# A change to a kernel

A Trainium2 kernel in Tile. Each change is traced through the code before it is run; then its result is given, and at the end why.

## The inputs

From the reference program:

~~~python
D_MODEL = 1024
BATCH = 1
SEQ = 128
DEPTH = 4
DEC_BATCH = 1
DEC_SEQ = 512
PAST_LEN = 128
GRID_W = 64
N_MIXERS = 4
N_DA = (DEPTH + 3) // 4
N_NA = (DEPTH + 2) // 4
N_GQ = (DEPTH + 1) // 4
N_HY = DEPTH // 4
Q_BLOCK = 128
D_FF = 4 * D_MODEL
DA_DH = 64
DA_HEADS = D_MODEL // (2 * DA_DH)
NA_DH = 64
NA_HEADS = D_MODEL // NA_DH
NA_WIN_ROWS = 8
NA_WIN_COLS = 16
GQ_DH = 64
GQ_HEADS = D_MODEL // GQ_DH
GQ_KV_HEADS = 4
GQ_GROUP = GQ_HEADS // GQ_KV_HEADS
HY_ORDER = 2
HY_SHORT = 3
HY_BANDS = 16
HY_EMB = 1 + 2 * HY_BANDS
HY_FFN = 64
HY_DECAY_MIN = 3.07
HY_DECAY_MAX = 15.35
ROPE_BASE = 10000.0
LN_EPS = 1e-5
RMS_EPS = 1e-6
DN_ALPHA = (2 * DEPTH) ** 0.25
DN_BETA = (8 * DEPTH) ** -0.25
NEG_INF = -1e30
kernel_name = "hybrid_diffusion_trunk_step"
_first_inputs = setup_inputs
_narrow_inputs = setup_inputs
~~~

The reference program's inputs, by name, type and shape:

~~~text
x_prompt: float32 [1, 128, 1024]
x_sample: float32 [1, 512, 1024]
c: float32 [1, 1024]
cache_da_k: float32 [1, 1, 128, 8, 128]
cache_da_v: float32 [1, 1, 128, 8, 128]
cache_na_k: float32 [1, 1, 128, 16, 64]
cache_na_v: float32 [1, 1, 128, 16, 64]
cache_gq_k: float32 [1, 1, 128, 4, 64]
cache_gq_v: float32 [1, 1, 128, 4, 64]
c_ctx: float32 [1024]
ada_w: float32 [4, 1024, 6144]
ada_b: float32 [4, 6144]
ln_g: float32 [4, 2, 1024]
ln_b: float32 [4, 2, 1024]
mlp_w1: float32 [4, 1024, 4096]
mlp_w2: float32 [4, 4096, 1024]
da_w_qkv: float32 [1, 1024, 3072]
da_w_o: float32 [1, 1024, 1024]
da_lambda: float32 [1, 4, 64]
da_subln_g: float32 [1, 128]
na_w_qkv: float32 [1, 1024, 3072]
na_w_o: float32 [1, 1024, 1024]
na_rel_bias: float32 [1, 16, 15, 31]
gq_w_qkv: float32 [1, 1024, 1536]
gq_w_o: float32 [1, 1024, 1024]
gq_q_norm: float32 [1, 64]
gq_k_norm: float32 [1, 64]
hy_w_in: float32 [1, 1024, 3072]
hy_short_w: float32 [1, 3, 3072]
hy_short_b: float32 [1, 3072]
hy_ffn_w1: float32 [1, 33, 64]
hy_ffn_b1: float32 [1, 64]
hy_ffn_w2: float32 [1, 64, 64]
hy_ffn_b2: float32 [1, 64]
hy_ffn_freq: float32 [1, 64]
hy_ffn_w3: float32 [1, 64, 4096]
hy_log_decay: float32 [1, 4096]
hy_filter_bias: float32 [1, 2, 1024]
hy_w_o: float32 [1, 1024, 1024]
~~~

## The kernel

This version passes the check below. Parts that the changes do not touch are left out, as marked.

~~~python
import math
from contextlib import ExitStack
import numpy as np
import concourse.bass as bass
import concourse.tile as tile
from concourse import mybir
from concourse._compat import with_exitstack
F32 = mybir.dt.float32
F32R = mybir.dt.float32r
AF = mybir.ActivationFunctionType
ALU = mybir.AluOpType
AX = mybir.AxisListType
PSUM = bass.MemoryType.PSUM
P = 128
D = 1024
KD = D // P
CTX = 128
LAT = 512
TOK = CTX + LAT
NT = TOK // P
HALF = TOK // 2
DFF = 4096
GRID_W = 64
ROWS = LAT // GRID_W
# ... lines 25 to 31 left out
LSZ = KD * TOK
# ... lines 33 to 40 left out
def pair_dims():
    lo = np.concatenate([np.arange(0, 16), np.arange(32, 48)])
    return lo, lo + 16
def pair_cols(base_a, base_b):
    lo, hi = pair_dims()
# ... lines 46 to 55 left out
def rope_angles():
# ... lines 57 to 60 left out
    col = (t % GRID_W).astype(np.float32)[None, :] * inv[:, None]
    return np.concatenate([row, col], 0).astype(np.float32)
def shape_constants():
# ... lines 64 to 74 left out
    head = (np.arange(P) // 32) % 2
    c["hmask"] = np.stack([np.where(head == 0, 0.125, 0.0), np.where(head == 1, 0.125, 0.0)], 1).astype(np.float32)
    c["hones"] = (head[:, None] == head[None, :]).astype(np.float32)
    qc = np.arange(P) // ROWS
    masks = []
    for b, lo in ((0, 0), (1, -8), (3, -16)):
        kc = lo + np.arange(2 * P) // ROWS
# ... lines 82 to 93 left out
    pos = np.zeros((P, NT), np.float32)
# ... lines 95 to 109 left out
def hy_times():
    e, cp, r = np.meshgrid(np.arange(2), np.arange(GRID_W // 2), np.arange(ROWS), indexing="ij")
    return (r * GRID_W + 2 * cp + e).reshape(4, P)
def dft_tables(t):
# ... lines 114 to 116 left out
    fwd = np.stack([np.cos(arg), np.sin(arg)], 2)
# ... lines 118 to 126 left out
def prepare(inp):
# ... lines 128 to 141 left out
    for nm, wq, cf in (("da", g["da_w_qkv"][0], da_cols), ("na", g["na_w_qkv"][0], na_cols)):
# ... lines 143 to 148 left out
    for nm, wo in (("da", g["da_w_o"][0]), ("na", g["na_w_o"][0]), ("gq", g["gq_w_o"][0]), ("hy", g["hy_w_o"][0])):
# ... lines 150 to 156 left out
    for nm in ("da", "na", "gq"):
# ... lines 158 to 160 left out
    kc = np.arange(3 * P) // ROWS - 16
    rk = np.arange(3 * P) % ROWS
    qc, rq = np.arange(P) // ROWS, np.arange(P) % ROWS
# ... lines 164 to 166 left out
    both = pair_cols(0, 64) % 64
# ... lines 168 to 183 left out
def finish(r):
    y = r["y"]
    out = [y[:CTX][None], y[CTX:][lat_inverse()][None]]
    for nm, cf, n in (("da", da_cols, 8), ("na", na_cols, 8), ("gq", lambda i: pair_cols(128 * i, 128 * i + 64), 2)):
        k = np.empty((P, n * P), np.float32)
        for j in range(n):
            k[:, cf(j)] = r[nm + "_ks"][j].T
        shp = {"da": (1, 1, P, 8, 128), "na": (1, 1, P, 16, 64), "gq": (1, 1, P, 4, 64)}[nm]
        out.append(k.reshape(shp))
        out.append(r[nm + "_vs"].reshape(shp))
    return tuple(out)
class Trunk:
    HL = 5
    RAW = 3
    NS = 16
    def __init__(self, ctx, tc, a, outs, layers):
        self.ctx, self.tc, self.nc, self.a, self.o, self.layers = ctx, tc, tc.nc, a, outs, layers
        e = ctx.enter_context
        self.base = e(tc.tile_pool(name="base", bufs=1))
        self.psum = e(tc.tile_pool(name="psum", bufs=1, space=PSUM))
        self.dram = e(tc.tile_pool(name="dram", bufs=1, space=bass.MemoryType.DRAM))
# ... lines 205 to 209 left out
        self.pending = None
        self.tn = 0
    def L(self, dt, name):
        return self.base.tile([P, LSZ], dt, tag="L", bufs=5, name=name)
    def S(self, dt, name, n=640):
        self.tn += 1
        return self.base.tile([P, n], dt, tag="S", bufs=self.NS, name=f"{name}{self.tn}")
    def small(self, n, name):
        self.tn += 1
        return self.base.tile([P, n], F32, tag="small", bufs=12, name=f"{name}{self.tn}")
    def scratch(self, n, name, bufs=2):
        self.tn += 1
        return self.scr.tile([P, n], F32, tag=name, bufs=bufs, name=f"{name}{self.tn}")
    def b1(self, shape, name):
        self.tn += 1
        return self.psum.tile(shape, F32, tag="b1", bufs=4, name=f"{name}{self.tn}")
    def b2(self, shape, name):
        self.tn += 1
        return self.psum.tile(shape, F32, tag="b2", bufs=2, name=f"{name}{self.tn}")
    def weight_order(self):
        out = []
        for l in self.layers:
            if l in (0, 1):
                nm = "da" if l == 0 else "na"
# ... lines 234 to 237 left out
            elif l == 2:
                nm = "gq"
                out += [("gq_v", 0), ("gq_v", 1)] + [("gq_qk", i) for i in range(10)]
            else:
                nm = "hy"
# ... lines 243 to 276 left out
    def mm3(self, ps, w, x, start, stop):
        mm = self.nc.tensor.matmul
        mm(ps, w[0], x[0], start=start, stop=False)
        mm(ps, w[0], x[1], start=False, stop=False)
        mm(ps, w[1], x[0], start=False, stop=stop)
# ... lines 282 to 288 left out
    def setup(self):
# ... lines 290 to 307 left out
        self.gs = b.tile([P, KD, 2], F32, name="gs")
        self.bs = b.tile([P, KD, 2], F32, name="bs")
# ... lines 310 to 320 left out
    def ada_gen(self, l, ahead):
        nc = self.nc
        steps = 3 * (KD + 1)
        bufs = [self.ada_load(l, i) for i in range(ahead)]
        ps = None
        for step in range(steps):
# ... lines 327 to 338 left out
            if k == KD:
                row = self.S(F32, "adarow", 512)
                nc.scalar.copy(row, ps)
                pt = self.b1([P, 4, P], "adat")
# ... lines 343 to 355 left out
            yield
    def load_gates(self, l, which):
        self.gate = []
        for s in range(2):
            for h in range(2):
                t = self.S(F32, "gate", 512)
                self.nc.sync.dma_start(t, self.gate_d[l, which, s:s + 1, h * 512:(h + 1) * 512].to_broadcast([P, 512]))
                self.gate.append(t)
    def load_ln(self, l, j, last=False):
        self.lng, self.lnb = [], []
        for h in range(2):
            for nm, dst in (("ln_g", self.lng), ("ln_b", self.lnb)):
                t = self.S(F32, nm, 512)
                self.nc.sync.dma_start(t, self.a[nm][l, j:j + 1, h * 512:(h + 1) * 512].to_broadcast([P, 512]))
                if not last:
                    self.nc.gpsimd.tensor_scalar(out=t, in0=t, scalar1=ALPHA, scalar2=None, op0=ALU.mult)
                dst.append(t)
    def residual(self, ps, t, q):
# ... lines 374 to 383 stand in the diff
        sc, sh = self.modt[ln % 2][:, base + 1], self.modt[ln % 2][:, base]
        g = self.lnt[:, l, j, 0, :].unsqueeze(2).to_broadcast([P, KD, 2])
        b = self.lnt[:, l, j, 1, :].unsqueeze(2).to_broadcast([P, KD, 2])
        nc.vector.scalar_tensor_tensor(out=self.gs, in0=sc, scalar=1.0, in1=g, op0=ALU.add, op1=ALU.mult)
        nc.vector.scalar_tensor_tensor(out=self.bs, in0=sc, scalar=1.0, in1=b, op0=ALU.add, op1=ALU.mult)
        nc.vector.tensor_add(self.bs, self.bs, sh)
    def new_h(self):
        self.hh = self.L(F32R, f"hh{self.tn}").rearrange("p (k t) -> p k t", k=KD)
        self.hl = self.L(F32R, f"hl_{self.tn}").rearrange("p (k t) -> p k t", k=KD)
    def ln_norm(self, t):
        nc = self.nc
        r = self.r[:, t]
        st = self.small(12, "st").rearrange("p (a b) -> p a b", a=2)
        for h in range(2):
            nc.vector.bn_stats(st[:, h], r[:, h * 512:(h + 1) * 512])
        mv = self.small(2, "mv")
        nc.vector.bn_aggr(mv, st)
        rs = self.small(2, "rs")
        nc.scalar.activation(rs[:, 0:1], mv[:, 1:2], AF.Sqrt, bias=self.eps[:, 0:1], scale=1.0)
# ... lines 403 to 409 stand in the diff
        pss = [self.b1([P, 4, P], "lnt") for _ in range(2)]
# ... lines 411 to 427 stand in the diff
            r = self.r[:, t, h * 512:(h + 1) * 512]
            nc.vector.tensor_mul(r, r, self.lng[h])
            nc.vector.tensor_add(r, r, self.lnb[h])
        nc.sync.dma_start(self.o["y"][t * P:(t + 1) * P, :], self.r[:, t])
    def flush(self):
        p, self.pending = self.pending, None
        if p:
            p()
    def sublayer_end(self, l, j, group, last=False):
        if not last:
            self.modulation(l, j)
# ... lines 439 to 452 stand in the diff
            ps = self.b1([P, 256], "wo")
            c = slice(t * P, (t + 1) * P)
            for kh in range(2):
                u = units[q, kh]
                for kk in range(4):
                    k = 4 * kh + kk
                    f = slice(kk * 256, (kk + 1) * 256)
                    self.mm3(ps, (oth[:, k, c], otl[:, k, c]), (u[:, 0, f], u[:, 1, f]), k == 0, k == KD - 1)
            self.residual(ps, t, q)
        split(0)
        self.load_gates(l, 0)
        for q in range(2):
            for kh in range(2):
                units[q, kh] = self.wget((nm + "_o", 2 * q + kh))
            for t in range(NT):
                if q == 0 and t + 1 < NT:
                    split(t + 1)
                group(t, q)
        self.load_ln(l, 0)
        for q in (2, 3):
            for kh in range(2):
                units[q, kh] = self.wget((nm + "_o", 2 * q + kh), ahead=1)
        self.sublayer_end(l, 0, lambda t, i: group(t, 2 + i))
    def mlp(self, l, nxt, last):
        nc = self.nc
        ada = self.ada_gen(nxt, 1) if nxt is not None else iter(())
        ff = {}
        done = [0, 0]
        def ada_step():
            done[0] += 1
            while done[1] < 27 * done[0] / 58:
                done[1] += 1
                next(ada, None)
        def evac(u, half_ps, f):
# ... lines 487 to 489 left out
            hi, lo = ff[u // 4][:, 0, u % 4], ff[u // 4][:, 1, u % 4]
# ... lines 491 to 499 left out
        def w1_first(u0):
            ts = [self.wget(("w1", l, u0))]
            pss = [self.b2([P, 2, 512], "w1")]
# ... lines 503 to 515 left out
        def w2_group(u, ch, q, t):
            ps = self.b1([P, 256], "w2")
            c = slice(t * P, (t + 1) * P)
            for kk in range(4):
                f = slice(kk * 256, (kk + 1) * 256)
                self.mm3(ps, (ff[ch][:, 0, kk, c], ff[ch][:, 1, kk, c]), (u[:, 0, f], u[:, 1, f]), kk == 0, kk == 3)
            self.residual(ps, t, q)
        for ch in range(8):
            ff[ch] = self.L(F32R, f"ff{ch}").rearrange("p (a f t) -> p a f t", a=2, f=4)
            if ch == 0:
                w1_first(0)
                rest = (2, 3)
                self.load_gates(l, 1)
            else:
                rest = range(4)
            for f in rest:
                w1_unit(4 * ch + f)
                ada_step()
            if ch == 0:
                continue
            for q in range(4):
                u = self.wget(("w2", l, 4 * (ch - 1) + q))
                for t in range(NT):
                    w2_group(u, ch - 1, q, t)
                ada_step()
        for _ in ada:
            pass
        self.load_ln(l, 1, last)
        units = [self.wget(("w2", l, 28 + q), ahead=1) for q in range(4)]
        def close(t, i):
            for q in (2 * i, 2 * i + 1):
                w2_group(units[q], 7, q, t)
        self.sublayer_end(l, 1, close, last)
    def v_gen(self, nm, gr, vv, chunks, state):
# ... lines 550 to 556 stand in the diff
            for k in range(KD):
                u, kk = us[k // 4], k % 4
                f = slice(kk * 256, (kk + 1) * 256)
                self.mm3(ps, (self.hh[:, k, c], self.hl[:, k, c]), (u[:, 0, f], u[:, 1, f]), k == 0, k == KD - 1)
                if k == 3:
                    yield 1310
            nc.scalar.copy(vv[:, chunks[t], :], ps)
            yield 1310
        nc.sync.dma_start(self.o[nm + "_vs"][:, gr * 256:(gr + 1) * 256], vv[:, chunks[0], :])
    def project(self, nm, i, x):
        t = self.wget((nm + "_qk", i))
        for half in range(2):
            ps = self.b1([P, HALF], "qk")
            yield from self.half_a(ps, t, half)
            self.nc.scalar.copy(x[:, half * HALF:(half + 1) * HALF], ps)
    def rope(self, x, cs):
        nc = self.nc
        sw = self.S(F32, "sw")
        nc.scalar.copy(sw[0:64], x[64:128])
        nc.scalar.copy(sw[64:128], x[0:64])
# ... lines 577 to 590 stand in the diff
            pads.append((hi, lo))
        return pads, cp
    def split(self, hi, lo, x):
        self.nc.scalar.copy(hi, x)
        self.nc.vector.tensor_sub(lo, x, hi.bitcast(F32))
    def softmax_stats(self, ps, m):
        self.nc.vector.tensor_reduce(m, ps, axis=AX.XY, op=ALU.max, negate=True)
    def transposed(self, pr, n):
# ... lines 599 to 601 left out
        while done < n:
            c = min(3, n - done)
            ps = self.b1([P, 3 * P], "ptp")
# ... lines 605 to 607 left out
            if c == 3:
                nc.scalar.copy(dst, ps[:, :c * P])
# ... lines 610 to 613 left out
    def run_units(self, units):
        st = {}
        n = len(units)
        feed = lambda: None
        for s in range(n + 3):
            opening = None
            if s < n:
                unit, opening, feed = units[s]
                if opening:
# ... lines 623 to 632 left out
    def o_split(self, o, gain=None, norm=None):
# ... lines 634 to 636 left out
        def split(t):
            if norm is not None:
                ov = o[:, t].rearrange("p (h d) -> p h d", h=8)
                nc.gpsimd.tensor_mul(ov, ov, norm[:, t].unsqueeze(2).to_broadcast([P, 8, P]))
            c = slice(t * P, (t + 1) * P)
            ps = self.b2([P, KD, P], "ot")
            for k in range(KD):
                nc.tensor.transpose(ps[:, k], o[:, t, k * P:(k + 1) * P], self.ident)
            hi, lo = oth[:, :, c], otl[:, :, c]
            if gain is None:
                nc.scalar.copy(hi, ps)
                nc.vector.tensor_sub(lo, ps, hi.bitcast(F32))
            else:
                nc.scalar.activation(hi, ps, AF.Copy, scale=gain)
                nc.vector.scalar_tensor_tensor(out=lo, in0=ps, scalar=gain, in1=hi.bitcast(F32), op0=ALU.mult, op1=ALU.subtract)
        return oth, otl, split
    def mixer_attn(self, l):
        nc, tc, a = self.nc, self.tc, self.a
        da = l == 0
        nm = "da" if da else "na"
        with tc.tile_pool(name=f"at{l}", bufs=1) as scr:
            self.scr = scr
            o = self.L(F32, f"o{l}").rearrange("p (t f) -> p t f", t=NT)
            vv = self.L(F32, f"vv{l}").rearrange("p (a c f) -> p a c f", a=2, c=10)
            def v_of(j):
                return vv[:, (j // 2) % 2]
            if da:
                cs = scr.tile([P, 2, TOK], F32, name="rope")
                nc.sync.dma_start(cs, a["rope"])
                ss = scr.tile([P, NT, 8], F32, name="ss")
                neglam = self.lam(scr)
                sub = scr.tile([P, 1], F32, name="sub")
                nc.sync.dma_start(sub, a["da_sub"])
                nc.vector.tensor_scalar(out=sub, in0=sub, scalar1=1.0 - LAM_INIT, scalar2=None, op0=ALU.mult)
                chunks = (0, 1, 2, 3, 4)
                cch = 5
            else:
                msk = scr.tile([P, 3, 256], F32, name="msk")
# ... lines 675 to 680 stand in the diff
                if j % 2 == 0:
                    v = vv[:, gr % 2]
                    nc.sync.dma_start(v[:, cch, :], a[nm + "_cv"][:, gr * 256:(gr + 1) * 256])
                    yield from self.v_gen(nm, gr, v, chunks, nm + "_vs")
                    if not da:
                        nc.sync.dma_start(v[0:64, 6:10, :], v[64:128, 1:5, :])
                        nc.sync.dma_start(v[64:128, 6:10, :], v[0:64, 2:6, :])
                q = self.S(F32, "q32")
                yield from self.project(nm, 2 * j, q)
                if da:
                    self.rope(q, cs)
                k = self.S(F32, "k32")
                ck = self.scratch(P, "ck")
                nc.sync.dma_start(ck, a[nm + "_ck"][j])
                yield from self.project(nm, 2 * j + 1, k)
                nc.sync.dma_start(self.o[nm + "_ks"][j], k[:, 0:CTX])
                if da:
                    self.rope(k, cs)
                heads[j] = {"q": q, "k": k, "ck": ck}
            def opening(j):
                for _ in preps[j]:
                    pass
                h = heads[j]
                k = h["k"]
                h["pads"], h["cp"] = self.q_pads(h["q"])
                h["kc"] = self.scratch(P, "kc")
                nc.vector.tensor_copy(h["kc"], k[:, 0:CTX])
                h["kh"], h["kl"] = self.S(F32R, "kh"), self.S(F32R, "kl")
                if da:
                    parts = ((0, LAT, k[:, CTX:]), (LAT, TOK, h["ck"]))
                else:
                    parts = ((0, 256, k[:, CTX:CTX + 256]), (256, 384, h["ck"]), (384, 640, k[:, CTX + 256:]))
                for c0, c1, src in parts:
                    self.split(h["kh"][:, c0:c1], h["kl"][:, c0:c1], src)
# ... lines 715 to 724 stand in the diff
                            break
                        debt[0] -= c
                if da:
                    us = [DaUnit(self, heads, v_of(j), o, j, i, neglam, ss) for i in range(4)]
                else:
                    us = [NaUnit(self, heads, v_of(j), o, j, h, i, msk) for h in range(2) for i in range(4)]
                cu = CtxUnit(self, heads, v_of(j)[:, 0], o, j, neglam if da else None, ss if da else None)
                us = us[:1] + [cu] + us[1:]
                for n, u in enumerate(us):
                    stream.append((u, (lambda j=j: opening(j)) if n == 0 else None, feed))
            self.run_units(stream)
            if da:
                nc.scalar.activation(ss, ss, AF.Sqrt, bias=self.eps[:, 1:2], scale=1.0 / 128)
                nc.vector.reciprocal(ss, ss)
            self.out_proj(l, nm, *(self.o_split(o, sub, ss) if da else self.o_split(o)))
    def lam(self, scr):
        nc = self.nc
        t = self.S(F32, "lamp", 256).rearrange("p (a b) -> p a b", a=4)
        nc.sync.dma_start(t.rearrange("p a b -> p (a b)"), self.a["da_lam"].to_broadcast([P, 256]))
        pr = self.S(F32, "lampr", 128).rearrange("p (a b) -> p a b", a=2)
        for i in range(2):
            nc.vector.tensor_mul(pr[:, i], t[:, 2 * i], t[:, 2 * i + 1])
        s = scr.tile([P, 2], F32, name="lams")
        nc.vector.tensor_reduce(s, pr, axis=AX.X, op=ALU.add)
        nc.scalar.activation(s, s, AF.Exp)
        out = scr.tile([P, 1], F32, name="neglam")
# ... lines 751 to 756 stand in the diff
        add = eng.tensor_add
        if i == 0:
            add(bm[:, 0:256], st[:, 128:384], msk[:, 0])
            eng.memset(bm[:, 256:384], 0.0)
        elif i == 1:
            add(bm[:, 0:192], st[:, 64:256], msk[:, 1, 0:192])
            eng.memset(bm[:, 192:320], 0.0)
            add(bm[:, 320:384], st[:, 256:320], msk[:, 1, 192:256])
        elif i == 2:
            add(bm[:, 0:64], st[:, 64:128], msk[:, 1, 0:64])
            eng.memset(bm[:, 64:192], 0.0)
            add(bm[:, 192:384], st[:, 128:320], msk[:, 1, 64:256])
        else:
            eng.memset(bm[:, 0:128], 0.0)
            add(bm[:, 128:384], st[:, 0:256], msk[:, 2])
        return bm
    def mixer_gq(self, l):
        nc, tc, a = self.nc, self.tc, self.a
        with tc.tile_pool(name=f"at{l}", bufs=1) as scr:
            self.scr = scr
            o = self.L(F32, f"o{l}").rearrange("p (t f) -> p t f", t=NT)
            vx = scr.tile([P, 6, 256], F32, name="gqv")
            hon = scr.tile([P, P], F32, name="hones")
            nc.sync.dma_start(hon, a["hones"])
            gg = scr.tile([P, 4], F32, name="gqg")
            nc.sync.dma_start(gg, a["gq_g"])
            cs = [self.S(F32, "rope") for _ in range(2)]
# ... lines 784 to 786 left out
            for _ in self.v_gen("gq", 0, vx, (0, 1, 2, 3, 4), "gq_vs"):
                pass
            qa = self.L(F32, "qall").rearrange("p (k t) -> p k t", k=KD)
# ... lines 790 to 797 left out
            late = []
            def tail(i, x, sq):
# ... lines 800 to 803 left out
                nc.scalar.activation(rs.rearrange("p (a b) -> p a b", a=2), ps[:, :, :HALF], AF.Sqrt, bias=self.eps[:, 1:2], scale=1.0 / 64)
# ... lines 805 to 807 left out
                nc.scalar.copy(sw[0:64], x[64:128])
                nc.scalar.copy(sw[64:128], x[0:64])
# ... lines 810 to 812 left out
                if i >= 2:
                    nc.vector.tensor_mul(qa[:, i - 2], x, rs)
# ... lines 815 to 817 left out
                kcs[i] = scr.tile([P, P], F32, name=f"kc{i}")
                nc.vector.tensor_copy(kcs[i], x[:, 0:CTX])
                ck = self.scratch(P, "ck")
                nc.sync.dma_start(ck, a["gq_ck"][i])
                kh, kl = self.S(F32R, "kh"), self.S(F32R, "kl")
                self.split(kh[:, 0:LAT], kl[:, 0:LAT], x[:, CTX:])
                self.split(kh[:, LAT:], kl[:, LAT:], ck)
                kk[i] = (kh, kl)
            for i in range(10):
                x = self.S(F32, "x32")
                sq = self.S(F32, "sq")
                for _ in self.project("gq", i, x):
                    pass
                nc.scalar.activation(sq, x, AF.Square)
                late.append((i, x, sq))
                if len(late) > 1:
# ... lines 834 to 841 stand in the diff
                us = [GqUnit(self, heads, vx, o, j, h, i) for h in range(2) for i in range(4)]
# ... lines 843 to 854 stand in the diff
            n = int(np.prod(src.shape[1:]))
            flat = src.rearrange("p a b c -> p (a b c)") if len(src.shape) == 4 else (
                src.rearrange("p a b -> p (a b)") if len(src.shape) == 3 else src.rearrange("p a b c d -> p (a b c d)"))
            for c in range(0, n, 512):
                w = min(512, n - c)
                t = self.S(F32, "dftin", 512)
                nc.sync.dma_start(t[:, :w], flat[:, c:c + w])
                self.split(hi[:, at + c:at + c + w], lo[:, at + c:at + c + w], t[:, :w])
            out[nm] = (hi[:, at:at + n], lo[:, at:at + n])
            at += n
        return out
    def sine(self, x):
        nc = self.nc
        self.tn += 1
# ... lines 869 to 874 left out
        nc.vector.tensor_scalar(out=v, in0=x, scalar1=1.0 / TWO_PI, scalar2=None, op0=ALU.mult)
        nc.vector.tensor_scalar(out=v, in0=v, scalar1=magic, scalar2=None, op0=ALU.add)
        nc.vector.tensor_scalar(out=v, in0=v, scalar1=-magic, scalar2=None, op0=ALU.add)
        for c in (c1, c2, c3):
            nc.vector.scalar_tensor_tensor(out=x, in0=v, scalar=-c, in1=x, op0=ALU.mult, op1=ALU.add)
        nc.vector.tensor_scalar(out=x, in0=x, scalar1=3.1415925, scalar2=-3.1415925, op0=ALU.min, op1=ALU.max)
        nc.scalar.activation(x, x, AF.Sin)
    def hy_filters(self, feed):
        nc, a = self.nc, self.a
        self.h_d = self.dram.tile([2, 4, 2, P, 4, 256], F32, name="h_d")
        self.hc_d = self.dram.tile([2, 4, P, 2, 256], F32, name="hc_d")
        tabs = self.dft_load(("hyfwd", "hyfwdc"))
        fwd = [t.rearrange("p (a b c) -> p a b c", a=4, b=2) for t in tabs["hyfwd"]]
        fwc = [t.rearrange("p (a b) -> p a b", a=2) for t in tabs["hyfwdc"]]
        with self.tc.tile_pool(name="hyf", bufs=1) as scr:
            hid = scr.tile([P, TOK], F32, name="hid")
            nc.vector.memset(hid, 0.0)
            pos = scr.tile([P, NT], F32, name="hypos")
            nc.sync.dma_start(pos, a["hypos"])
            hb = scr.tile([64, 3], F32, name="hyb")
            nc.sync.dma_start(hb, a["hy_b"])
            w12 = scr.tile([P, 2, 64], F32, name="hyw12")
# ... lines 897 to 902 left out
            for i in range(2):
                ps = self.b2([P, 2, 512], "hid")
                for h in range(2):
                    nc.tensor.matmul(ps[0:64, h, :HALF], w12[:, i], x[:, h * HALF:(h + 1) * HALF], start=True, stop=True)
                nc.vector.tensor_scalar(out=hid[0:64].rearrange("p (a b) -> p a b", a=2), in0=ps[0:64, :, :HALF], scalar1=hb[:, i:i + 1], scalar2=hb[:, 2:3], op0=ALU.add, op1=ALU.mult)
                self.sine(hid[0:64])
                x = hid
                feed()
            ha, hb2 = self.S(F32R, "ha"), self.S(F32R, "hb")
# ... lines 912 to 982 stand in the diff
            for ct in range(2):
                t = self.wget(("hy_in", self.wi_hy), ahead=1)
                self.wi_hy += 1
                u = self.S(F32, "u")
                for half in range(2):
                    if half and self.pending:
                        self.flush()
                    ps = self.b1([P, HALF], "hyin")
                    yield from self.half_a(ps, t, half)
                    nc.scalar.copy(u[:, half * HALF:(half + 1) * HALF], ps)
# ... lines 993 to 995 left out
    def hy_conv(self, x, u, w):
        nc = self.nc
        w0, w1, w2, b = (w[:, i:i + 1] for i in range(4))
        def acc(dst, src, wt):
            nc.vector.scalar_tensor_tensor(out=dst, in0=src, scalar=wt, in1=dst, op0=ALU.mult, op1=ALU.add)
        ul = u[:, CTX:].rearrange("p (c e r) -> p e c r", e=2, r=ROWS)
        xl = x[:, CTX:].rearrange("p (e c r) -> p e c r", e=2, r=ROWS)
        for e in range(2):
            nc.scalar.activation(xl[:, e], ul[:, e], AF.Identity, bias=b, scale=w1)
        nc.scalar.activation(x[:, 0:CTX], u[:, 0:CTX], AF.Identity, bias=b, scale=w1)
# ... lines 1006 to 1014 left out
    def hy_order(self, gr, o, zin, gates, natural, tabs, work, feed):
        nc = self.nc
        fwd, inv, fwc, ivc = tabs
        hs = self.base.tile([P, 2, 1024], F32, tag="hl", bufs=self.HL, name=f"hs{self.tn}")
        nc.sync.dma_start(hs, self.h_d[o, gr].rearrange("k p j c -> p k (j c)"))
        hs = hs.rearrange("p k (q s c) -> p k q s c", q=2, s=2)
# ... lines 1021 to 1037 left out
        py = [self.b1([P, 2, 256], "py") for _ in range(2)]
# ... lines 1039 to 1044 left out
        for kt in range(2):
            kc = slice(kt * P, kt * P + P)
# ... lines 1047 to 1082 left out
        ps = self.b1([P, 2, 256], "zfc")
# ... lines 1084 to 1101 left out
    def mixer_hy(self, l):
        nc, a = self.nc, self.a
        with self.tc.tile_pool(name=f"hy{l}", bufs=1) as scr:
# ... lines 1105 to 1118 left out
            fwd = [t.rearrange("p (a b c) -> p a b c", a=4, b=2) for t in tb["hyfwd"]]
            inv = [t.rearrange("p (a b c d) -> p a b c d", a=2, b=2, c=2) for t in tb["hyinv"]]
            fwc = [t.rearrange("p (a b) -> p a b", a=2) for t in tb["hyfwdc"]]
# ... lines 1122 to 1126 left out
            debt = [0.0]
            for g in range(4):
                for o in range(2):
                    stop = (g, 2) if o == 0 else (g + 1, 0)
                    def feed(ns):
                        debt[0] += ns
                        while debt[0] > 0 and stop + (1,) not in xs:
                            c = next(gen, None)
                            if c is None:
                                break
                            debt[0] -= c
# ... lines 1138 to 1155 left out
    def start(self):
# ... lines 1157 to 1159 left out
        bufs = self.L(F32, "adaw0")
# ... lines 1161 to 1168 left out
        for _ in ada:
# ... lines 1170 to 1182 left out
    def run(self):
        tc = self.tc
        self.start()
        for n, l in enumerate(self.layers):
# ... lines 1187 to 1193 left out
            with tc.tile_pool(name=f"mlp{l}", bufs=1) as scr:
# ... lines 1195 to 1197 left out
class Unit:
    def score_mm(self, ps, q, kh, kl, cols):
        mm = self.k.nc.tensor.matmul
        qh, ql = q
# ... lines 1202 to 1204 left out
class GqUnit(Unit):
    def __init__(self, k, heads, v, o, j, h, i):
# ... lines 1207 to 1209 left out
        self.vcol = slice(kv * 64, kv * 64 + 64)
        self.head = gq_heads(j)[h]
    def scores(self):
        k, hd = self.k, self.heads[self.j]
        ps = k.b2([P, 2, 512], "s")
        self.score_mm(ps, hd["pads"][self.h], hd["kh"], hd["kl"], FULL)
        m = k.small(2, "m")
        k.softmax_stats(ps[:, :, :HALF], m[:, 0:1])
        e = k.S(F32, "e")
        k.nc.scalar.activation(e.rearrange("p (a b) -> p a b", a=2), ps[:, :, :HALF], AF.Exp, bias=m[:, 0:1], scale=1.0, accum_out=m[:, 1:2])
# ... lines 1220 to 1223 left out
    def values(self, st):
        pt, m = st
        k, nc = self.k, self.k.nc
        ps = k.b1([P, 64], "pv")
        for c in range(5):
            nc.tensor.matmul(ps, pt[:, c * P:(c + 1) * P], self.v[:, 1 + c, self.vcol], start=c == 0, stop=c == 4)
        r = k.small(2, "ri")
        nc.vector.reciprocal(r[:, 0:1], m[:, 1:2])
        nc.vector.tensor_scalar(out=self.o[:, 1 + self.i, self.head * 64:self.head * 64 + 64], in0=ps, scalar1=r[:, 0:1], scalar2=None, op0=ALU.mult)
FULL = [((slice(None), h, slice(0, HALF)), slice(h * HALF, (h + 1) * HALF)) for h in range(2)]
class NaUnit(Unit):
    START = (0, 64, 192, 256)
    CHUNK = (1, 6, 7, 3)
    def __init__(self, k, heads, v, o, j, h, i, msk):
        self.k, self.heads, self.v, self.o, self.j, self.h, self.i, self.msk = k, heads, v, o, j, h, i, msk
        self.qs = slice(i * P, (i + 1) * P)
        self.head = 2 * j + h
# ... lines 1241 to 1250 stand in the diff
        m = k.small(4, "m")
        e = k.S(F32, "e", 384)
        nc.vector.tensor_tensor_reduce(out=e, in0=ps[:, 0, 0:384], in1=bm, op0=ALU.add, op1=ALU.max, scale=1.0, scalar=-3.0e38, accum_out=m[:, 2:3])
        nc.vector.tensor_scalar(out=m[:, 0:1], in0=m[:, 2:3], scalar1=-1.0, scalar2=None, op0=ALU.mult)
        nc.scalar.activation(e, e, AF.Exp, bias=m[:, 0:1], scale=1.0, accum_out=m[:, 1:2])
        return e, m
# ... lines 1257 to 1259 left out
    def values(self, st):
        pt, m = st
        k, nc = self.k, self.k.nc
        ps = k.b1([P, 64], "pv")
        for c in range(3):
            nc.tensor.matmul(ps, pt[:, c * P:(c + 1) * P], self.v[:, self.CHUNK[self.i] + c, self.vcol], start=c == 0, stop=c == 2)
        r = k.small(2, "ri")
        nc.vector.reciprocal(r[:, 0:1], m[:, 1:2])
        nc.vector.tensor_scalar(out=self.o[:, 1 + self.i, self.head * 64:self.head * 64 + 64], in0=ps, scalar1=r[:, 0:1], scalar2=None, op0=ALU.mult)
def da_combine(nc, e0, e1, m, neglam):
    nc.vector.reciprocal(m[:, 4:6], m[:, 2:4])
    nc.vector.tensor_mul(m[:, 5:6], m[:, 5:6], neglam)
    nc.vector.tensor_scalar(out=e1, in0=e1, scalar1=m[:, 5:6], scalar2=None, op0=ALU.mult)
# ... lines 1273 to 1279 stand in the diff
        self.k, self.heads, self.v, self.o, self.j, self.i, self.neglam, self.ss = k, heads, v, o, j, i, neglam, ss
        self.qs = slice(i * P, (i + 1) * P)
        self.vcol = slice((j % 2) * P, (j % 2) * P + P)
    def scores(self):
        k, nc, hd = self.k, self.k.nc, self.heads[self.j]
        m = k.small(6, "m")
        es = []
        for h in range(2):
            ps = k.b2([P, 2, 512], "s")
            self.score_mm(ps, hd["pads"][h], hd["kh"], hd["kl"], FULL)
            k.softmax_stats(ps[:, :, :HALF], m[:, h:h + 1])
            e = k.S(F32, "e")
            nc.scalar.activation(e.rearrange("p (a b) -> p a b", a=2), ps[:, :, :HALF], AF.Exp, bias=m[:, h:h + 1], scale=1.0, accum_out=m[:, 2 + h:3 + h])
            es.append(e)
# ... lines 1294 to 1297 left out
    def values(self, pt):
        k, nc = self.k, self.k.nc
        ps = k.b1([P, P], "pv")
# ... lines 1301 to 1303 left out
class CtxUnit(Unit):
    def __init__(self, k, heads, v, o, j, neglam, ss, gq=False):
        self.k, self.heads, self.v, self.o, self.j, self.neglam, self.ss, self.gq = k, heads, v, o, j, neglam, ss, gq
    def scores(self):
        k, nc, hd = self.k, self.k.nc, self.heads[self.j]
        ps = k.b1([P, 2, P], "sc")
        for h in range(2):
            nc.tensor.matmul(ps[:, h], hd["cp"][:, h], hd["kc"], start=True, stop=True)
# ... lines 1312 to 1325 left out
    def values(self, st):
# ... lines 1327 to 1333 left out
        ps = k.b1([P, 2, 64], "pv")
        for h in range(2):
            if self.gq:
                head, vc = gq_heads(j)[h], (2 * (j // 4) + h) * 64
            else:
                head, vc = 2 * j + h, ((2 * j + h) % 4) * 64
# ... lines 1340 to 1357 left out
~~~

## The check

Each version is built for the chip and then run in the instruction-level simulator with its race detector on. The run must end, and the outputs must be finite and agree with the reference within bounds. A version can fail by a data race, a semaphore race, a deadlock, NaN or inf, wrong values, a read of memory that it has not written, or a refusal by the build. The simulator fills memory that was never written with NaN and refuses most reads of bytes that still belong to an earlier tile. Tile gives a tile its slot at its first write; tiles of one tag take their slots in the order in which the code first writes them, while other ready work may be reordered; a deadlock over slots is found when the kernel is built.

## Change 1, to the kernel above

~~~diff
--- before.py
+++ after.py
@@ -374,10 +374,10 @@
         nc = self.nc
         s = 0 if t == 0 else 1
         self.tn += 1
-        tmp = self.base.tile([P, 256], F32, tag="gtmp", bufs=2, name=f"gtmp{self.tn}")
+        tmp = self.base.tile([P, 256], F32, tag="gtmp", bufs=3, name=f"gtmp{self.tn}")
         nc.vector.tensor_mul(tmp, ps, self.gate[2 * s + q // 2][:, (q % 2) * 256:(q % 2) * 256 + 256])
         rv = self.r[:, t, q * 256:(q + 1) * 256]
-        nc.vector.tensor_add(rv, rv, tmp)
+        nc.gpsimd.tensor_add(rv, rv, tmp)
     def modulation(self, l, j):
         nc = self.nc
         ln, base = (l, 2) if j == 0 else (l + 1, 0)
@@ -403,7 +403,7 @@
         nc.vector.reciprocal(rs[:, 0:1], rs[:, 0:1])
         nc.vector.scalar_tensor_tensor(out=rs[:, 1:2], in0=mv[:, 0:1], scalar=-1.0, in1=rs[:, 0:1], op0=ALU.mult, op1=ALU.mult)
         nc.scalar.activation(r, r, AF.Identity, bias=rs[:, 1:2], scale=rs[:, 0:1])
-    def ln_out(self, t):
+    def ln_out(self, t, between=None):
         nc = self.nc
         s = 0 if t == 0 else 1
         c = slice(t * P, (t + 1) * P)
@@ -411,17 +411,25 @@
         for k in range(KD):
             nc.tensor.transpose(pss[k // 4][:, k % 4], self.r[:, t, k * P:(k + 1) * P], self.ident)
         for h in range(2):
+            if h and between:
+                between()
             x = self.S(F32, "h32", 512).rearrange("p (a b) -> p a b", a=4)
             for i in range(4):
                 k = 4 * h + i
-                nc.scalar.activation(x[:, i], pss[h][:, i], AF.Identity, bias=self.bs[:, k, s:s + 1], scale=self.gs[:, k, s:s + 1])
+                b, g = self.bs[:, k, s:s + 1], self.gs[:, k, s:s + 1]
+                if i < 3:
+                    nc.scalar.activation(x[:, i], pss[h][:, i], AF.Identity, bias=b, scale=g)
+                else:
+                    nc.vector.tensor_scalar(out=x[:, i], in0=pss[h][:, i], scalar1=g, scalar2=b, op0=ALU.mult, op1=ALU.add)
             f = slice(4 * h, 4 * h + 4)
             nc.scalar.copy(self.hh[:, f, c], x)
             nc.vector.tensor_sub(self.hl[:, f, c], x, self.hh[:, f, c].bitcast(F32))
-        for h in range(2):
-            r = self.r[:, t, h * 512:(h + 1) * 512]
-            nc.gpsimd.tensor_mul(r, r, self.lng[h])
-            nc.gpsimd.tensor_add(r, r, self.lnb[h])
+    def ln_residual(self):
+        for t in range(NT):
+            for h in range(2):
+                r = self.r[:, t, h * 512:(h + 1) * 512]
+                self.nc.gpsimd.tensor_mul(r, r, self.lng[h])
+                self.nc.gpsimd.tensor_add(r, r, self.lnb[h])
     def ln_final(self, t):
         nc = self.nc
         for h in range(2):
@@ -439,14 +447,18 @@
             self.new_h()
         for t in range(NT):
             group(t, 0)
+            group(t, 1)
             if t and not last:
-                self.ln_out(t - 1)
-            group(t, 1)
-            self.ln_norm(t)
+                self.ln_out(t - 1, lambda t=t: self.ln_norm(t))
+            else:
+                self.ln_norm(t)
             if last:
                 self.ln_final(t)
         if not last:
-            self.pending = lambda: self.ln_out(NT - 1)
+            def rest():
+                self.ln_out(NT - 1)
+                self.ln_residual()
+            self.pending = rest
     def out_proj(self, l, nm, oth, otl, split):
         units = {}
         def group(t, q):
@@ -550,7 +562,7 @@
         nc = self.nc
         us = [self.wget((nm + "_v", 2 * gr + kh)) for kh in range(2)]
         for t in range(NT):
-            if t == 3 and self.pending:
+            if t == 2 and self.pending:
                 self.flush()
             ps = self.b1([P, 256], "v")
             c = slice(t * P, (t + 1) * P)
@@ -577,14 +589,14 @@
         nc.vector.tensor_mul(x, x, cs[:, 0])
         nc.vector.tensor_mul(sw, sw, cs[:, 1])
         nc.vector.tensor_add(x, x, sw)
-    def q_pads(self, x):
+    def q_pads(self, x, room=None):
         nc = self.nc
         lat = slice(CTX, TOK)
         pads = []
-        cp = self.scratch(256, "qc", 1).rearrange("p (a b) -> p a b", a=2)
+        cp = (self.scratch(256, "qc", 1) if room is None else self.S(F32, "qc", 256)).rearrange("p (a b) -> p a b", a=2)
         for h in range(2):
             m = self.hmask[:, h:h + 1]
-            hi, lo = self.S(F32R, "qh", 512), self.S(F32R, "ql", 512)
+            hi, lo = (room[:, 2 * h], room[:, 2 * h + 1]) if room is not None else (self.S(F32R, "qh", 512), self.S(F32R, "ql", 512))
             nc.scalar.activation(hi, x[:, lat], AF.Copy, scale=m)
             nc.vector.scalar_tensor_tensor(out=lo, in0=x[:, lat], scalar=m, in1=hi.bitcast(F32), op0=ALU.mult, op1=ALU.subtract)
             nc.vector.tensor_scalar(out=cp[:, h], in0=x[:, 0:CTX], scalar1=m, scalar2=None, op0=ALU.mult)
@@ -675,6 +687,8 @@
                 nc.sync.dma_start(msk, a["namask"])
                 chunks = (0, 1, 2, 4, 5)
                 cch = 3
+                self.strips = {}
+                self.na_strip(0)
             heads = {}
             def prep(j):
                 gr = j // 2
@@ -715,10 +729,11 @@
             preps = [prep(j) for j in range(8)]
             stream = []
             for j in range(8):
+                n_units = 5 if da else 9
                 def feed(j=j, debt=[0.0]):
                     if j == 7:
                         return
-                    debt[0] += 5200 if da else 2600
+                    debt[0] += (27000 if (j + 1) % 2 == 0 else 13500) / n_units
                     while debt[0] > 0:
                         c = next(preps[j + 1], None)
                         if c is None:
@@ -751,6 +766,9 @@
         nc.vector.tensor_sub(out, s[:, 1:2], s[:, 0:1])
         nc.vector.tensor_scalar(out=out, in0=out, scalar1=-LAM_INIT, scalar2=None, op0=ALU.add)
         return out
+    def na_strip(self, head):
+        self.strips[head] = self.scratch(384, "strip")
+        self.nc.sync.dma_start(self.strips[head], self.a["na_bias"][head])
     def na_bias(self, st, msk, i):
         bm = self.S(F32, "bm", 384)
         eng = self.nc.gpsimd
@@ -834,8 +852,9 @@
                     tail(*late.pop(0))
             tail(*late.pop(0))
             heads = {}
+            room = self.L(F32R, "qroom")[:, 0:4096].rearrange("p (a b c) -> p a b c", a=2, b=4)
             def opening(j):
-                pads, cp = self.q_pads(qa[:, j])
+                pads, cp = self.q_pads(qa[:, j], room[:, j % 2])
                 heads[j] = {"pads": pads, "cp": cp, "kh": kk[j // 4][0], "kl": kk[j // 4][1], "kc": kcs[j // 4]}
             stream = []
             for j in range(8):
@@ -843,12 +862,17 @@
                 cu = CtxUnit(self, heads, vx[:, 0], o, j, None, None, gq=True)
                 us = us[:1] + [cu] + us[1:]
                 for n, u in enumerate(us):
-                    stream.append((u, (lambda j=j: opening(j)) if n == 0 else None, lambda: None))
+                    stream.append((u, None, (lambda j=j: opening(j + 1)) if n == 4 and j < 7 else lambda: None))
+            opening(0)
             self.run_units(stream)
             self.out_proj(l, "gq", *self.o_split(o))
     def dft_load(self, names):
         nc = self.nc
-        hi, lo = self.L(F32R, f"dfth{self.tn}"), self.L(F32R, f"dftl{self.tn}")
+        if sum(int(np.prod(self.a[nm].shape[1:])) for nm in names) * 2 <= LSZ:
+            both = self.L(F32R, f"dft{self.tn}")
+            hi, lo = both[:, 0:LSZ // 2], both[:, LSZ // 2:LSZ]
+        else:
+            hi, lo = self.L(F32R, f"dfth{self.tn}"), self.L(F32R, f"dftl{self.tn}")
         out, at = {}, 0
         for nm in names:
             src = self.a[nm]
@@ -912,71 +936,86 @@
             nc.scalar.copy(hb2, hid)
             nc.scalar.copy(ha[0:64], hid[0:64])
             nc.vector.tensor_sub(ha[64:128], hid[0:64], hb2[0:64].bitcast(F32))
-            for o in range(2):
-                for ch in range(2):
-                    self.hy_filter_chunk(scr, o, ch, (ha, hb2), pos, fwd, fwc, feed)
-    def hy_filter_chunk(self, scr, o, ch, hid, pos, fwd, fwc, feed):
+            ab = [self.L(F32R, f"ab{i}")[:, 0:4096].rearrange("p (l t c) -> p l t c", l=2, t=4) for i in range(2)]
+            chunks = [(o, g) for o in range(2) for g in range(4)]
+            todo = []
+            for n, (o, g) in enumerate(chunks):
+                self.hy_filter_taps(o, g, (ha, hb2), pos, ab[n % 2], todo)
+                todo.append(self.hy_filter_dft(o, g, ab[n % 2], fwd, fwc))
+                for _ in range(3):
+                    feed()
+            for f in todo:
+                for _ in f:
+                    pass
+    def hy_filter_taps(self, o, g, hid, pos, ab, todo):
         nc, a = self.nc, self.a
-        col = slice(ch * 512, ch * 512 + 512)
-        w3, ex = [], []
+        w = self.S(F32, "w3", 512)
+        e = self.S(F32, "ld", 512)
         for d in range(2):
-            c = (2 * o + d) * D + ch * 512
-            w = self.S(F32, "w3", 512)
+            c = (2 * o + d) * D + g * 256
             for h in range(2):
-                nc.sync.dma_start(w[64 * h:64 * h + 64], a["hy_w3"][:, c:c + 512])
-            wh, wl = self.S(F32R, "w3h", 512), self.S(F32R, "w3l", 512)
-            self.split(wh, wl, w)
-            e = self.S(F32, "ld", 512)
-            nc.sync.dma_start(e, a["hy_ld"][0:1, c:c + 512].to_broadcast([P, 512]))
-            nc.scalar.activation(e, e, AF.Exp)
-            w3.append((wh, wl))
-            ex.append(e)
-        fb = self.S(F32, "fb", 512)
-        nc.sync.dma_start(fb[0:1], a["hy_fb"][o:o + 1, col])
-        big = [self.L(F32R, f"ab{i}_{self.tn}")[:, 0:4096].rearrange("p (s t c) -> p s t c", s=2, t=4) for i in range(2)]
-        small = [[self.S(F32R, "abc", 512) for i in range(2)] for s in range(2)]
+                nc.sync.dma_start(w[64 * h:64 * h + 64, d * 256:(d + 1) * 256], a["hy_w3"][:, c:c + 256])
+            nc.sync.dma_start(e[:, d * 256:(d + 1) * 256], a["hy_ld"][0:1, c:c + 256].to_broadcast([P, 256]))
+        fb = self.S(F32, "fb", 256)
+        nc.sync.dma_start(fb[0:1], a["hy_fb"][o:o + 1, g * 256:(g + 1) * 256])
+        nc.scalar.activation(e, e, AF.Exp)
+        wh, wl = self.S(F32R, "w3h", 512), self.S(F32R, "w3l", 512)
+        self.split(wh, wl, w)
+        self.hyc = [self.S(F32R, "abc", 512) for _ in range(2)]
+        late = []
+        def finish(t, v):
+            hi, lo = (self.hyc[0], self.hyc[1]) if t == 0 else (ab[:, 0, t - 1], ab[:, 1, t - 1])
+            self.split(hi, lo, v)
         for t in range(NT):
-            ps = self.b2([P, 2, 512], "filt")
-            g = []
-            for d in range(2):
-                for i in range(2):
-                    nc.tensor.matmul(ps[:, d], hid[i][:, t * P:(t + 1) * P], w3[d][i], start=i == 0, stop=i == 1)
-                w = self.S(F32, "win", 512)
-                nc.scalar.activation(w, ex[d], AF.Exp, scale=pos[:, t:t + 1])
-                nc.vector.tensor_mul(w, w, ps[:, d])
-                g.append(w)
-            first = t in (0, 1)
-            if first:
-                nc.vector.memset(g[1][0:1], 0.0)
-            for s in range(2):
-                v = self.S(F32, "ab", 512)
-                nc.gpsimd.tensor_tensor(out=v, in0=g[0], in1=g[1], op=ALU.add if s == 0 else ALU.subtract)
-                if first and s == 0:
-                    nc.vector.tensor_add(v[0:1], v[0:1], fb[0:1])
-                hi, lo = (small[s][0], small[s][1]) if t == 0 else (big[0][:, s, t - 1], big[1][:, s, t - 1])
-                self.split(hi, lo, v)
-            feed()
+            ps = self.b1([P, 512], "filt")
+            c = slice(t * P, (t + 1) * P)
+            nc.tensor.matmul(ps, hid[0][:, c], wh, start=True, stop=False)
+            nc.tensor.matmul(ps, hid[1][:, c], wl, start=False, stop=True)
+            win = self.S(F32, "win", 512)
+            nc.scalar.activation(win, e, AF.Exp, scale=pos[:, t:t + 1])
+            nc.vector.tensor_mul(win, win, ps)
+            if t in (0, 1):
+                nc.vector.memset(win[0:1, 256:512], 0.0)
+                nc.vector.tensor_add(win[0:1, 0:256], win[0:1, 0:256], fb[0:1])
+            v = self.S(F32, "ab", 512)
+            nc.gpsimd.tensor_add(v[:, 0:256], win[:, 0:256], win[:, 256:512])
+            nc.gpsimd.tensor_sub(v[:, 256:512], win[:, 0:256], win[:, 256:512])
+            late.append((t, v))
+            if len(late) > 1:
+                finish(*late.pop(0))
+            if todo and next(todo[0], None) is None:
+                todo.pop(0)
+        finish(*late.pop(0))
+        while todo:
+            for _ in todo.pop(0):
+                pass
+    def hy_filter_dft(self, o, g, ab, fwd, fwc):
+        nc = self.nc
+        hyc = self.hyc
         for kt in range(2):
             kc = slice(kt * P, kt * P + P)
-            for s in range(2):
-                ps = self.b2([P, 2, 512], "hs")
-                for par in range(2):
+            ps = self.b2([P, 2, 512], "hs")
+            for par in range(2):
+                for s in range(2):
                     for h in range(2):
                         i = 2 * par + h
-                        self.mm3(ps[:, par], (fwd[0][:, i, s, kc], fwd[1][:, i, s, kc]), (big[0][:, s, i], big[1][:, s, i]), h == 0, h == 1)
-                od = self.S(F32, "od", 512)
-                nc.scalar.copy(od, ps[:, 1])
-                for q in range(2):
-                    r = self.S(F32, "hout", 512)
-                    nc.vector.tensor_tensor(out=r, in0=ps[:, 0], in1=od, op=ALU.add if q == 0 else ALU.subtract)
-                    nc.sync.dma_start(self.h_d[o, 2 * ch:2 * ch + 2, kt, :, 2 * q + s, :].rearrange("g p c -> p g c"), r.rearrange("p (g c) -> p g c", g=2))
-            feed()
+                        x = slice(s * 256, s * 256 + 256)
+                        self.mm3(ps[:, par, x], (fwd[0][:, i, s, kc], fwd[1][:, i, s, kc]), (ab[:, 0, i, x], ab[:, 1, i, x]), h == 0, h == 1)
+                yield
+            od = self.S(F32, "od", 512)
+            nc.scalar.copy(od, ps[:, 1])
+            for q in range(2):
+                r = self.S(F32, "hout", 512)
+                nc.vector.tensor_tensor(out=r, in0=ps[:, 0], in1=od, op=ALU.add if q == 0 else ALU.subtract)
+                nc.sync.dma_start(self.h_d[o, g, kt, :, 2 * q:2 * q + 2, :], r.rearrange("p (s c) -> p s c", s=2))
+        ps = self.b1([P, 512], "hsc")
         for s in range(2):
-            ps = self.b1([P, 512], "hsc")
-            self.mm3(ps, (fwc[0][:, s], fwc[1][:, s]), (small[s][0], small[s][1]), True, True)
-            r = self.S(F32, "hout", 512)
-            nc.scalar.copy(r, ps)
-            nc.sync.dma_start(self.hc_d[o, 2 * ch:2 * ch + 2, :, s, :].rearrange("g p c -> p g c"), r.rearrange("p (g c) -> p g c", g=2))
+            x = slice(s * 256, s * 256 + 256)
+            self.mm3(ps[:, x], (fwc[0][:, s], fwc[1][:, s]), (hyc[0][:, x], hyc[1][:, x]), True, True)
+        r = self.S(F32, "hout", 512)
+        nc.scalar.copy(r, ps)
+        nc.sync.dma_start(self.hc_d[o, g].rearrange("p s c -> p (s c)"), r)
+        yield
     def hy_in_gen(self, parts, xs):
         nc = self.nc
         for gr, p in parts:
@@ -1241,10 +1280,9 @@
         self.vcol = slice((self.head % 4) * 64, (self.head % 4) * 64 + 64)
     def scores(self):
         k, nc, hd = self.k, self.k.nc, self.heads[self.j]
-        if self.i == 0:
-            hd["strip", self.h] = k.scratch(384, "strip")
-            nc.sync.dma_start(hd["strip", self.h], k.a["na_bias"][self.head])
-        bm = k.na_bias(hd["strip", self.h], self.msk, self.i)
+        if self.i == 0 and self.head + 1 < 16:
+            k.na_strip(self.head + 1)
+        bm = k.na_bias(k.strips[self.head], self.msk, self.i)
         ps = k.b2([P, 2, 512], "s")
         s0 = self.START[self.i]
         self.score_mm(ps, hd["pads"][self.h], hd["kh"], hd["kl"], [((slice(None), 0, slice(0, 384)), slice(s0, s0 + 384))])
@@ -1273,7 +1311,7 @@
     nc.vector.scalar_tensor_tensor(out=e0, in0=e0, scalar=m[:, 4:5], in1=e1, op0=ALU.mult, op1=ALU.add)
 def da_out(k, ps, o, ss, t, j):
     k.nc.vector.tensor_copy(o[:, t, j * P:(j + 1) * P], ps)
-    junk = k.scratch(P, "junk")
+    junk = k.scratch(P, "junk", 1)
     k.nc.scalar.activation(junk, ps, AF.Square, accum_out=ss[:, t, j:j + 1])
 class DaUnit(Unit):
     def __init__(self, k, heads, v, o, j, i, neglam, ss):
~~~

### Trace

1. Hunks, in order.
 - `residual`: `gtmp` goes from 2 to 3 bufs; the add into `self.r` moves to gpsimd.
 - `ln_out`: gains `between`; block i = 3 moves from scalar to vector, reading PSUM tag b1. The gain and offset on `self.r` move to `ln_residual`.
 - `sublayer_end`: new order; `pending` becomes `rest`.
 - `v_gen`: the flush moves from t = 3 to t = 2.
 - `q_pads`: optional `room`, with cp then taken from tag S.
 - NA: strips are loaded one head ahead into scratch tag `strip`, 2 bufs. The feed debt changes.
 - gq: one L tile `qroom`; `opening(j + 1)` is placed in a feed.
 - `dft_load`: both halves share one L tile when they fit.
 - Hyena filters: rewritten as `hy_filter_taps` plus a generator `hy_filter_dft`; `self.hyc` and the list `todo` are new.
 - `junk`: 2 bufs to 1.

2. Residual add on gpsimd. Operands are `rv` (a slice of `self.r`) and `tmp`, a tile of `self.base`, which is SBUF. The Trainium skill's PSUM page bars GpSimd from PSUM only; the PSUM read stays in `nc.vector.tensor_mul(tmp, ps, ...)`. One more 1 KiB `gtmp` slot is small growth. Legal.

3. Vector in `ln_out`. `tensor_scalar(out=x[:, i], in0=pss[h][:, i], scalar1=g, scalar2=b, op0=mult, op1=add)` has one PSUM tensor and two [P, 1] F32 scalars. It computes gs·x + bs, as the scalar form does. ScalarE and VectorE both read one bank; Tile serializes same-bank pairs within a tensor. Closed.

4. Does the delayed `ln_residual` miss a reader of `self.r`? `ln_out(t)` transposes the normalized `self.r[:, t]`, and for t = 0..3 these come before `rest`, which does `ln_out(4)` and then `ln_residual()` over t = 0..4. The next additions to `self.r` come from the next `out_proj` or from `w2_group`. The v_gen flush at t = 2 and the one in `hy_in_gen` precede the output projection. Where the MLP flushes is left out (lines 503 to 515). With `between`, `ln_norm(t)` touches tile t and the transposes of t - 1 are already written. No fault shown.

5. v_gen at t = 2: hh columns of token tile 4 are first needed at t = 4, after the flush. Closed by `if t == 2 and self.pending`.

6. NA strips. `na_strip(0)` runs at setup. Head 0 at i = 0 loads strip 1; head 1 at i = 0 loads strip 2 into strip 0's slot, whose last reader, head 0 with i = 3, is earlier in the code. Head 15 loads nothing, by `self.head + 1 < 16`. Each key exists before `k.strips[self.head]`. Sound.

7. gq. `room` is 4096 of 5120 elements, viewed as a = 2, b = 4, c = 512; `room[:, j % 2]` gives [P, 4, 512], and `room[:, 2 * h]` gives [P, 512], matching `x[:, lat]`. `opening(j + 1)` overwrites the half used by j - 1; at n = 4 of j, units at most three stages behind all belong to j. How often `run_units` calls `feed` is left out; a repeat would only rewrite equal values.

8. `dft_load`: from the views a = 4, b = 2, c = 256, `hyfwd` has 2048 elements and `hyfwdc` 2·128 = 256, so 2304·2 = 4608 ≤ 5120. Each half has 2560 elements. Fits.

9. Filter arithmetic. `fb` was formerly added only to the sum; now `win[0:1, 0:256]` carries it into the difference too. The difference meets the sine table (s = 1), and row 0 of tiles 0 and 1 is time 0, where the sine is 0. The printed table line `np.stack([np.cos(arg), np.sin(arg)], 2)` supports this; how `arg` is formed is left out. `w` is fully written: two 64-row halves for each d. No fault shown here.

10. The hand-over of generators. Trip n = 0: `todo` is empty, so taps(0) steps nothing; `todo.append(self.hy_filter_dft(0, 0, ab[0], ...))` only creates the generator, and no line of its body runs.
 Trip n = 1: taps(1) sets `self.hyc = [...]` to fresh tiles. At t = 0 the line `if todo and next(todo[0], None) is None:` starts generator 0. Its body takes `hyc = self.hyc`, already chunk 1's tiles. It then issues kt = 0, par = 0 (4 `mm3`) and reaches a bare `yield`.

11. What does that `next` return? A bare `yield` yields `None`. The test `next(...) is None` is therefore true while the generator is still alive, and `todo.pop(0)` drops it after its first step. At t = 1..4 `todo` is empty; `while todo:` at the end of taps finds nothing. So for chunk 0, par = 1, kt = 1, the `dma_start` into `self.h_d[o, g, kt, ...]` and the one into `self.hc_d[o, g]` are never issued.

12. Middle trip n = 4: generator 3 is dropped at t = 0 in the same way. Last trip n = 7: generator 6 is dropped, then generator 7 is appended. `for f in todo: for _ in f: pass` runs only generator 7, in full, with its own `hyc`. So only `h_d[1, 3]` and `hc_d[1, 3]` are ever written; the other seven (o, g) pairs are not.

13. Does anyone read them? `hy_order` does `nc.sync.dma_start(hs, self.h_d[o, gr].rearrange("k p j c -> p k (j c)"))` for g in 0..3 and o in 0..1. The first is (o, g) = (0, 0), bytes no instruction wrote. `h_d` is allocated anew in `hy_filters` with no other printed writer. The DRAM tile does have one writer (chunk 7); the unwritten part holds the NaN fill. The step-10 mix of `hyc` never matters, as the reading part of those generators is not issued.

14. Could the build stop first? The dropped generators leave a b2 tile written and never read, and `hyc` tiles written and never read by a matmul; both end at their last access, so no slot is held. Live S tiles in taps: ha, hb, w, e, fb, wh, wl, two hyc, and a few win and v tiles, within 16. No cycle shows.

15. `junk` with one slot: each activation rewrites a tile nothing reads; only serialization.

16. Weighing. The dropped generators are certain on every schedule, since they are lost while the Python is traced. The forecast is a failure at the first load of `h_d[0, 0]`, a read of DRAM never written. If that load is let through, NaN follows in the convolution and the output, so E is the nearest alternative to G.

Verdict before the run: it reads memory that it has not written, or goes out of bounds (chance of passing: 3 in 100).

### Result

The version produced NaN or inf.

~~~text
NonfiniteError: h_d_87 has 262144 nan elements, 100%
~~~

## Trying a fix

Steps 10 to 13 found it: the 262144 NaN elements in h_d_87 are one `self.h_d[o, gr]` slice, 2·128·4·256. The repair must pop only exhausted generators. Once they survive, each also needs its own chunk's `hyc`, so that is passed at creation.

~~~diff
--- before.py
+++ after.py
@@ -942,5 +942,5 @@
             for n, (o, g) in enumerate(chunks):
                 self.hy_filter_taps(o, g, (ha, hb2), pos, ab[n % 2], todo)
-                todo.append(self.hy_filter_dft(o, g, ab[n % 2], fwd, fwc))
+                todo.append(self.hy_filter_dft(o, g, ab[n % 2], fwd, fwc, self.hyc))
                 for _ in range(3):
                     feed()
@@ -984,5 +984,5 @@
             if len(late) > 1:
                 finish(*late.pop(0))
-            if todo and next(todo[0], None) is None:
+            if todo and next(todo[0], True):
                 todo.pop(0)
         finish(*late.pop(0))
@@ -990,7 +990,6 @@
             for _ in todo.pop(0):
                 pass
-    def hy_filter_dft(self, o, g, ab, fwd, fwc):
-        nc = self.nc
-        hyc = self.hyc
+    def hy_filter_dft(self, o, g, ab, fwd, fwc, hyc):
+        nc = self.nc
         for kt in range(2):
             kc = slice(kt * P, kt * P + P)
~~~

A live generator now returns None and stays; its five steps meet t = 0..4, and `while todo:` meets only exhaustion. All eight slices get written, each from its own `hyc` and its own half of `ab`. The added pair of `hyc` tiles brings the S tiles live at t = 1 to about 13 of 16. The `hs` tile spans steps but uses one b2 slot. Left-out feed work and a fault hidden elsewhere are the remaining risks. Chance of passing: 85 in 100.

The patched version passed the check.

The run confirms that the two edits together suffice in the simulator; the patched version was not run on a chip. Neither edit was tested alone, so the run does not separately prove the passing of `self.hyc`, though the code calls for it. The patch cures the fault and gives up nothing: chunk n's spectrum work is still interleaved with the taps of chunk n + 1. The count of about 13 of 16 S tiles leaves out tiles held by unprinted code.

## Why change 1 failed

The deciding rule is Python's generator protocol: a bare `yield` hands out `None`, so a default of `None` cannot mark exhaustion. A generator's body also runs only from its first `next`, so an attribute read there has whatever value it holds by then.

Before the change, `hy_filter_chunk` did the taps and the spectra in one plain call, with `small` as a local list, so nothing could be dropped or rebound. A chip would be harmed too: seven of eight filter spectra would be whatever DRAM held.

The trace in hindsight. The cause was reached, but the failure was named as a read of memory never written; the check reported it as NaN, the alternative in step 16. Step 11 decided it, and steps 12 and 13 carried it to the unwritten slices.

Step 10's second fault, the late reading of `self.hyc`, is real but was masked by the dropped generators; the patched version mends both.

Steps 4, 7, 9 and 14 partly rest on left-out lines (the MLP flush, `run_units`, `arg`, other S tiles). The patched version keeps those changes, and its pass shows no fault there in the simulator.

To carry over. When work is moved into a Python generator stepped by hand, check what each `yield` returns against the exhaustion test, and check when the body first reads shared attributes.
